# A change to a kernel

A Trainium2 kernel in Tile. Each change is traced through the code before it is run; then its result is given, and at the end why.

## The inputs

From the reference program:

~~~python
D_MODEL = 1024
BATCH = 1
SEQ = 512
DEPTH = 2
RWKV_WIDTH = D_MODEL // 2
RWKV_HEAD_DIM = 64
RWKV_HEADS = RWKV_WIDTH // RWKV_HEAD_DIM
W_LORA = 64
A_LORA = 64
G_LORA = 128
RWKV_PROJ = 3 * RWKV_WIDTH + W_LORA + A_LORA + G_LORA
RWKV_NORM_EPS = 64e-5
POOL_WINDOWS = (2, 4, 8, 16)
POOL_GROUPS = len(POOL_WINDOWS)
POOL_WIDTH = D_MODEL // 2
POOL_GROUP_DIM = POOL_WIDTH // POOL_GROUPS
EVEN_PROJ = RWKV_PROJ + POOL_WIDTH
CONV_CHANNELS = D_MODEL // 2
CONV_WIDTH = 31
RET_WIDTH = D_MODEL // 2
RET_HEAD_DIM = 64
RET_HEADS = RET_WIDTH // RET_HEAD_DIM
RET_CHUNK = 128
ROPE_BASE = 10000.0
ODD_PROJ = 2 * CONV_CHANNELS + 4 * RET_WIDTH
MIX_WIDTH = D_MODEL
MOE_GROUPS = 4
EXPERTS_PER_GROUP = 8
N_EXPERTS = MOE_GROUPS * EXPERTS_PER_GROUP
TOP_K_IN_GROUP = 2
D_EXPERT = 128
ALPHA = (2.0 * DEPTH) ** 0.25
BETA = (8.0 * DEPTH) ** -0.25
LN_EPS = 1e-5
kernel_name = "hybrid_rwkv7_pool_conformer_retention_hmoe"
_first_inputs = setup_inputs
~~~

The reference program's inputs, by name, type and shape:

~~~text
x: float32 [1, 512, 1024]
ev_w_in: float32 [1, 1024, 2304]
ev_mu: float32 [1, 1792]
ev_w0: float32 [1, 512]
ev_w2: float32 [1, 64, 512]
ev_a0: float32 [1, 512]
ev_a2: float32 [1, 64, 512]
ev_g2: float32 [1, 128, 512]
ev_k_k: float32 [1, 512]
ev_k_a: float32 [1, 512]
ev_r_k: float32 [1, 8, 64]
ev_lnx_g: float32 [1, 512]
ev_lnx_b: float32 [1, 512]
ev_pool_w: float32 [1, 4, 128, 128]
ev_pool_scale: float32 [1, 512]
ev_w_out: float32 [1, 1024, 1024]
od_w_in: float32 [1, 1024, 3072]
od_conv_w: float32 [1, 31, 512]
od_conv_b: float32 [1, 512]
od_cln_g: float32 [1, 512]
od_cln_b: float32 [1, 512]
od_gn_g: float32 [1, 512]
od_gn_b: float32 [1, 512]
od_w_out: float32 [1, 1024, 1024]
ln_mix_g: float32 [2, 1024]
ln_mix_b: float32 [2, 1024]
rg_w: float32 [2, 1024, 4]
rg_b: float32 [2, 4]
re_w: float32 [2, 1024, 32]
re_b: float32 [2, 32]
e_w1: float32 [2, 32, 1024, 128]
e_w3: float32 [2, 32, 1024, 128]
e_w2: float32 [2, 32, 128, 1024]
ln_ffn_g: float32 [2, 1024]
ln_ffn_b: float32 [2, 1024]
~~~

## The kernel

This version passes the check below. Parts that the changes do not touch are left out, as marked.

~~~python
import math
from contextlib import ExitStack
import concourse.bass as bass
import concourse.tile as tile
from concourse import mybir
from concourse.masks import make_identity
from concourse._compat import with_exitstack
F32 = mybir.dt.float32
F32R = mybir.dt.float32r
BF16 = mybir.dt.bfloat16
I32 = mybir.dt.int32
AF = mybir.ActivationFunctionType
OP = mybir.AluOpType
AX = mybir.AxisListType
PSUM = bass.MemoryType.PSUM
DRAM = bass.MemoryType.DRAM
D = 1024
S = 512
NT = S // 128
KT = D // 128
ALPHA = 4.0 ** 0.25
LN_EPS = 1e-5
RWKV_EPS = 64e-5
EM05 = math.exp(-0.5)
MANUAL = True
class Flow:
    HOP = {"PE": 0.2, "V": 0.13, "A": 0.2, "G": 0.13, "D": 0.0}
    def __init__(self, nc, slack=0.0, lead=1.1):
        self.nc, self.slack, self.lead = nc, slack, lead
        self.free = {e: 0.0 for e in ("PE", "V", "A", "G", "D")}
        self.made, self.used, self.rings, self.place, self.rooms, self.log = {}, {}, {}, {}, {}, []
        self.version = 0
        self.done = set()
        self.columns, self.warm = {}, {0: False}
        self.pe, self.V, self.A, self.G, self.D = (
            Flow.Engine(self, n, e) for n, e in (("PE", nc.tensor), ("V", nc.vector), ("A", nc.scalar), ("G", nc.gpsimd),
                                                 ("D", nc.sync)))
    class Engine:
        def __init__(self, flow, name, engine):
            self.flow, self.name, self.engine = flow, name, engine
        def __getattr__(self, op):
            f = getattr(self.engine, op)
            def call(*args, **kw):
                r = f(*args, **kw)
                self.flow.note(self.name, op, args, kw, r)
# ... lines 46 to 52 stand in the diff
        if e == "PE":
            n = math.prod(out.shape[1:])
# ... lines 55 to 71 stand in the diff
        out, ins = (kw["out"] if "out" in kw else aps[0]), []
        for v in aps:
            if v is not out:
                ins.append(v)
        t0 = self.free["D" if op == "dma_start" else e]
        for v in ins:
            t0 = max(t0, self.at(v, e))
        k = out.tensor.name
        if k not in self.made:
            n, ring = self.enter(out.tensor)
            bufs = out.tensor.bufs or out.tensor.tag_meta.bufs
            if n >= bufs:
                t0 = max(t0, self.used.get(ring[n - bufs], 0.0) + 0.1)
# ... lines 85 to 91 stand in the diff
        self.made[k] = (ready, d)
        self.used[k] = max(self.used.get(k, 0.0), ready)
        for v in ins:
            k = v.tensor.name
            self.used[k] = max(self.used.get(k, 0.0), t1)
        self.log.append((e, op, t0, t1, r, getattr(self, 'cur', '-')))
    def enter(self, tensor):
        ring = self.rings.setdefault(tensor.tag, [])
        if tensor.name not in self.place:
            self.place[tensor.name] = len(ring)
            ring.append(tensor.name)
        return self.place[tensor.name], ring
    TICK, enough = 3.4133, 3300
    def is_warm(self, k):
        return k > 0 and self.columns.get(k - 1, 0.0) >= self.enough
    def clocked(self, t, c, out, lhs, op):
        passes = 1 if op == "transpose" or lhs.dtype != F32 else 2
        cols = passes * math.prod(out.shape[1:]) * lhs.shape[0] / 128
        left = c
        while left > 1e-9:
            k = int(t / self.TICK + 1e-9)
            rate = 1.0 if self.is_warm(k) else 0.5
            d = min(left / rate, (k + 1) * self.TICK - t)
            self.columns[k] = self.columns.get(k, 0.0) + cols * d * rate / c
            left -= d * rate
            t += d
        return t
    def at(self, v, e):
        t, s = self.made.get(v.tensor.name, (0.0, "D"))
        if s == e:
            return t + (0.0 if e == "PE" else 0.06 if e == "A" else 0.127)
        return t + self.HOP[s] + (0.16 if e == "PE" else 0.0)
    def wait(self, *keys):
        while not set(keys) <= self.done:
            yield None
    def take(self, pool, shape, name, bufs):
        taken = self.rooms.setdefault(name, [])
        while len(taken) >= bufs and not taken[-bufs]:
            yield None
        t = pool.tile(shape, F32, name=name)
        self.enter(t.tensor)
        taken.append(False)
        self.version += 1
        return t, (taken, len(taken) - 1)
    def give(self, room):
        room[0][room[1]] = True
        self.version += 1
    def run(self, streams):
        state = [[g, None] for g in streams]
        for st in state:
            st[1] = next(st[0])
        while state:
            best, moved = None, False
            k, part = divmod(self.free["PE"], self.TICK)
            short = self.columns.get(k, 0.0) < self.enough * self.lead * part / self.TICK
            for st in sorted(state, key=lambda st: not (short and st[0].__name__ == "dense")):
                while st[1] is None:
                    n = len(self.done), self.version
                    try:
                        st[1] = next(st[0])
                    except StopIteration:
                        state.remove(st)
                        moved = True
                        break
                    if st[1] is None and n == (len(self.done), self.version):
                        break
                    moved = True
                if st[1] is None:
                    continue
                e, needs = st[1]
                t = max([self.free[e]] + [self.at(v, e) for v in needs])
                if best is None or t < best[0] - self.slack:
                    best = t, st
            if best is None:
                if not moved:
                    raise RuntimeError("every stream is blocked")
                continue
            st = best[1]
            self.cur = st[0].__name__
            try:
# ... lines 172 to 208 left out
class Kernel:
# ... lines 210 to 230 left out
        self.xp = self.ctx.enter_context(self.tc.tile_pool(name="xp", bufs=1))
# ... lines 232 to 239 left out
    def mixer0(self):
        nc, tc, a = self.nc, self.tc, self.a
        flow = self.flow = Flow(nc)
        V, G, A, PE = flow.V, flow.G, flow.A, flow.pe
# ... lines 244 to 246 left out
        with ctx:
            enter = ctx.enter_context
            sp = enter(tc.tile_pool(name="m0", bufs=1))
# ... lines 250 to 256 left out
            py = enter(tc.tile_pool(name="py", bufs=1, space=PSUM))
# ... lines 258 to 277 left out
                    raws[n] = wp.tile([128, nk, m], F32, name="wr")
                    flow.D.dma_start(raws[n], w[128 * r0:128 * (r0 + nk), c0:c0 + m].rearrange("(k p) c -> p k c", p=128))
            def halve(raw, eng, e):
                hi = wp.tile(list(raw.shape), F32R, name="wh")
                lo = wp.tile(list(raw.shape), F32R, name="wl")
                nk, n = raw.shape[1:]
# ... lines 284 to 342 left out
            bank = lambda pool, shape, name: flow.take(pool, [128] + shape, name, 2)
# ... lines 344 to 351 left out
            def unit(parts):
# ... lines 353 to 356 left out
                for k, (lhs, rhs) in enumerate(parts):
# ... lines 358 to 366 left out
            def dense():
                for n, job in enumerate(jobs):
# ... lines 369 to 376 left out
                    else:
                        left = pT if job[0] == "p" else yT
                        for t, h in tokens(job[2]):
                            ts = slice(128 * t, 128 * t + 128)
                            c = slice(0, 512) if job[2] is not None else slice(512 * h, 512 * h + 512)
                            yield from unit([([q[:, k, ts] if left is pT else q[k][:, ts] for q in left],
                                              [w[:, i, c] for w in wt]) for i, k in enumerate(job[1])])
# ... lines 384 to 386 left out
            def evacuate():
                n, begun = -1, set()
                for job in jobs:
                    if not isinstance(job, int):
                        for t, h in tokens(job[2]):
# ... lines 392 to 394 left out
                            xs = self.x[:, t, 512 * h:512 * h + 512]
                            V.scalar_tensor_tensor(xs, xs, 1.0 if (t, h) in begun else ALPHA, units[n], op0=OP.mult, op1=OP.add)
# ... lines 397 to 431 left out
            def product(needs, shape, f, e):
                ps, room = yield from bank(pm, shape, "pm")
# ... lines 434 to 444 left out
            def prep():
                for i in range(4):
# ... lines 447 to 455 left out
                    flow.give(room)
# ... lines 457 to 462 left out
                    flow.give(room)
# ... lines 464 to 494 left out
                    flow.give(room)
# ... lines 496 to 509 left out
                    flow.give(room)
# ... lines 511 to 516 left out
                    flow.give(room)
# ... lines 518 to 522 left out
            def across(ps, lhsT, rhs, out="p", **kw):
                kw = kw or dict(start=True, stop=True)
                for c in range(4):
                    for s in range(2):
                        for h in range(2):
                            p = h ^ s
                            i, o = (H2[h], H2[p]) if out == "p" else (H2[p], H2[h])
                            mm(ps[h if out == "p" else p][o:o + 64, c], lhsT(c, h, p)[i:i + 64], rhs(c, h, p)[i:i + 64], **kw)
            mk = lambda n: masks[:, n, :].unsqueeze(1).to_broadcast([128, 4, 64])
            idb = self.idc.unsqueeze(1).to_broadcast([128, 4, 64])
            def pair(shape):
                out = []
                for _ in range(2):
                    out.append((yield from bank(pi, shape, "pi")))
                return out
            def solve():
                for i in range(4):
# ... lines 540 to 544 left out
                    by = d["by"] = dp.tile([128, 2, 4, 2, 64], F32, name="by")
# ... lines 546 to 549 left out
                    for h, (ps, room) in enumerate(pss):
# ... lines 551 to 557 left out
                        flow.give(room)
# ... lines 559 to 572 left out
                    for lev in range(1, 6):
                        X = []
                        for g in range(2):
                            ps, room = yield from bank(pi, [4, 64], "pi")
# ... lines 577 to 580 left out
                            flow.give(room)
                            if lev + 2 < 6:
                                level_mask(lev + 2, g, G)
                        for g in range(2):
                            ps, room = yield from bank(pi, [4, 64], "pi")
# ... lines 586 to 593 left out
                            flow.give(room)
                    yield from wait(("side", i))
                    aa, wu = d["aa"], []
                    for h in range(2):
                        ps, room = yield from bank(pi, [4, 2, 64], "pi")
# ... lines 599 to 606 left out
                        flow.give(room)
# ... lines 608 to 614 left out
                    for p, (ps, room) in enumerate(pss):
# ... lines 616 to 619 left out
                        flow.give(room)
# ... lines 621 to 633 left out
                    for p, (ps, room) in enumerate(pss):
                        yield "V", (ps,)
                        V.tensor_tensor(N[:, :, p], ps, pcol[:, :, p:p + 1].to_broadcast([128, 4, 64]), op=OP.mult)
                        flow.give(room)
                    done.add(("in", i))
            def side():
                for i in range(4):
# ... lines 641 to 658 left out
                    flow.give(room)
# ... lines 660 to 663 left out
                    flow.give(room)
# ... lines 665 to 668 left out
                    flow.give(room)
# ... lines 670 to 675 left out
                    for _ in range(2):
                        pss.append((yield from bank(pm, [4, 2, 64], "pm")))
                    yield "PE", (d["kt"], ar)
                    across([ps for ps, _ in pss], lambda c, h, p: k8[:, 2 * c + p], lambda c, h, p: ar[:, :, 2 * c + p])
                    for h, (ps, room) in enumerate(pss):
# ... lines 681 to 684 left out
                        flow.give(room)
# ... lines 686 to 690 left out
                    flow.give(room)
# ... lines 692 to 694 left out
                    flow.give(room)
# ... lines 696 to 699 left out
            def states():
                for i in range(4):
# ... lines 702 to 722 left out
                    for c in range(1, 8):
                        if c < 7:
                            ps, room = yield from bank(pm, [64], "pm")
# ... lines 726 to 730 left out
                            flow.give(room)
# ... lines 732 to 744 left out
            def heads():
                for i in range(4):
# ... lines 747 to 761 left out
                    G.tensor_tensor(rs, rs, self.nhalf.unsqueeze(2).to_broadcast([128, 2, 4]), op=OP.pow)
# ... lines 763 to 779 left out
                    flow.give(room)
# ... lines 781 to 791 left out
            def pools():
                for g in range(4):
# ... lines 794 to 810 left out
                    flow.give(room)
# ... lines 812 to 820 left out
            def room(pool, name):
                def take(shape):
                    t, r = yield from bank(pool, shape, name)
                    return t, lambda: flow.give(r)
# ... lines 825 to 827 left out
    def mixer1(self):
        nc, tc, a, x = self.nc, self.tc, self.a, self.x
        flow = self.flow = Flow(nc)
        V, G, A, PE = flow.V, flow.G, flow.A, flow.pe
        mm = PE.matmul
        ctx = ExitStack()
        with ctx:
            enter = ctx.enter_context
            wp = enter(tc.tile_pool(name="w1", bufs=2))
            bp = enter(tc.tile_pool(name="b1", bufs=2))
            sp = enter(tc.tile_pool(name="m1", bufs=1))
            pp = enter(tc.tile_pool(name="pp1", bufs=2, space=PSUM))
            pt = enter(tc.tile_pool(name="pt1", bufs=2, space=PSUM))
# ... lines 841 to 845 left out
                    ("qkv", 4), ("qkv", 5), ("gr", 0), ("gr", 1), ("oc", 0), ("oc", 1), ("or", 0), ("or", 1)]
            shapes = {"conv": lambda i: (W, 0, KT, ((512 + 128 * i, 128), (128 * i, 128))),
                      "qkv": lambda i: (W, 0, KT, ((1024 + 256 * i, 256),)),
                      "gr": lambda i: (W, 0, KT, ((2560 + 256 * i, 256),)),
                      "oc": lambda h: (Wo, 0, 4, ((512 * h, 512),)),
                      "or": lambda h: (Wo, 4, 4, ((512 * h, 512),))}
            raws, halved = {}, {}
            def fetch(n):
                if n < len(jobs):
                    w, r, nk, cols = shapes[jobs[n][0]](jobs[n][1])
                    raws[n] = wp.tile([128, nk, sum(m for _, m in cols)], F32, name="wr")
                    c0 = 0
                    for c, m in cols:
                        flow.D.dma_start(raws[n][:, :, c0:c0 + m],
                                         w[128 * r:128 * (r + nk), c:c + m].rearrange("(k p) c -> p k c", p=128))
                        c0 += m
            fetch(0)
            vec = sp.tile([128, 36], F32, name="vec1")
            nc.sync.dma_start(vec, a["c_odd"])
            cb, clg, clb, gng, gnb = (vec[:, 4 * i:4 * i + 4] for i in range(5))
            lfg, lfb = vec[:, 20:28], vec[:, 28:36]
            cwr = sp.tile([31, 512], F32, name="cwr")
            nc.sync.dma_start(cwr, a["od_conv_w"][0])
            fetch(1)
            rows = sp.tile([128, 2, D], F32, name="rows", tag="sgr")
            for i, n in enumerate(("ln_ffn_g", "ln_ffn_b")):
                nc.sync.dma_start(rows[:, i], a[n][0].unsqueeze(0).to_broadcast([128, D]))
            cs = sp.tile([128, NT, 2, 32], F32, name="cs")
            nc.sync.dma_start(cs, a["c_rot"])
            dm = sp.tile([128, 8, 128], F32, name="dm")
            nc.sync.dma_start(dm, a["c_decay"])
            xz = sp.tile([128, 4, 128], F32, name="xz")
            nc.sync.dma_start(xz, a["c_xi"])
            ze = sp.tile([128, 12], F32, name="ze")
            nc.sync.dma_start(ze, a["c_zeta"])
            xT = self.x_room()
            acc = [sp.tile([128, S], F32, name=f"acc{i}") for i in range(4)]
            qkv = [sp.tile([128, 3, 512], F32, name=f"qkv{t}") for t in range(NT)]
            cw = sp.tile([128, 4, 31], F32, name="cw")
            mc, mr, us, rn, units, sgr = [], {}, {}, {}, [], []
            done, wait = flow.done, flow.wait
            bank = lambda pool, shape, name: flow.take(pool, [128] + shape, name, 2)
            def weights():
                for n in range(len(jobs)):
                    if n >= 2:
                        yield from wait(("wdone", n - 2))
                    raw = raws.pop(n)
                    hi = wp.tile(list(raw.shape), F32R, name="wh")
                    lo = wp.tile(list(raw.shape), F32R, name="wl")
                    cuts = [slice(0, raw.shape[1] // 2), slice(raw.shape[1] // 2, raw.shape[1])]
                    for k in cuts:
                        yield "A", (raw,)
                        A.copy(hi[:, k], raw[:, k])
                    for i, k in enumerate(cuts):
                        e = "V" if n < 3 and i else "G"
                        yield e, (hi,)
                        (V if e == "V" else G).tensor_tensor(lo[:, k], raw[:, k], hi[:, k].bitcast(F32), op=OP.subtract)
                    halved[n] = hi, lo
                    done.add(("w", n))
                    fetch(n + 2)
            def join(t):
                xs = x[:, t, :]
                st = bp.tile([128, 2, 6], F32, name=f"jst{t}", bufs=1)
                for h in range(2):
                    yield "V", (xs,)
                    V.bn_stats(st[:, h, :], xs[:, 512 * h:512 * h + 512])
                mv = bp.tile([128, 2], F32, name=f"jmv{t}", bufs=1)
                V.bn_aggr(mv, st.rearrange("p a b -> p (a b)"))
                rs = bp.tile([128, 1], F32, name=f"jrs{t}", bufs=1)
                V.tensor_scalar(rs, mv[:, 1:2], LN_EPS, None, op0=OP.add)
                yield "G", (rs,)
                G.tensor_tensor(rs, rs, self.nhalf, op=OP.pow)
                yield "V", (rs,)
                nm = bp.tile([128, 1], F32, name=f"jnm{t}", bufs=1)
                V.scalar_tensor_tensor(nm, mv[:, 0:1], -1.0, rs, op0=OP.mult, op1=OP.mult)
                yield "A", (nm,)
                A.activation(xs, xs, AF.Identity, scale=rs, bias=nm)
                for g in range(2):
                    ps, room = yield from bank(pt, [4, 128], "pt")
                    yield "PE", (xs,)
# ... lines 926 to 932 stand in the diff
                        c = 4 * g + k
                        if g:
                            V.tensor_scalar(xf[:, k], ps[:, k], lfg[:, c:c + 1], lfb[:, c:c + 1], op0=OP.mult, op1=OP.add)
                        else:
                            A.activation(xf[:, k], ps[:, k], AF.Identity, scale=lfg[:, c:c + 1], bias=lfb[:, c:c + 1])
                    flow.give(room)
                    ts = slice(128 * t, 128 * t + 128)
                    yield "A", (xf,)
                    A.copy(xT[0][g][:, :, ts], xf)
# ... lines 942 to 947 stand in the diff
            def affine():
                yield from wait("xT")
                for t in range(NT):
                    for i, op in enumerate((OP.mult, OP.add)):
                        yield "G", (x, rows)
                        G.tensor_tensor(x[:, t, :], x[:, t, :], rows[:, i], op=op)
                    done.add(("xn", t))
            def kernels():
                ps, room = yield from bank(pt, [4, 31], "pt")
                yield "PE", (cwr,)
                for i in range(4):
                    PE.transpose(ps[:, i, :], cwr[:, 128 * i:128 * i + 128], self.ident[:31, :31])
                yield "V", (ps,)
                V.tensor_copy(cw, ps)
                flow.give(room)
                done.add("cw")
            def taps(ids):
                yield from wait("cw")
                for i in ids:
                    yield from wait(("u", i))
                    u = us[i]
                    yield "V", (u,)
                    V.tensor_scalar(acc[i], u[:, 30:], cw[:, i, 30:31], cb[:, i:i + 1], op0=OP.mult, op1=OP.add)
                    for j in range(30):
                        yield "V", (acc[i],)
                        V.scalar_tensor_tensor(acc[i], u[:, j:j + S], cw[:, i, j:j + 1], acc[i], op0=OP.mult, op1=OP.add)
                    done.add(("conv", i))
            def unit(parts, n=S):
                k0 = len(units)
                if k0 >= 2:
                    yield from wait(("read", k0 - 2))
                ps = None
                for k, (lhs, rhs) in enumerate(parts):
                    yield "PE", (lhs[0], lhs[1], rhs[0], rhs[1])
                    if ps is None:
                        ps = pp.tile([128, n], F32, name="pp")
                        units.append(ps)
                    for p, q in ((0, 0), (0, 1), (1, 0)):
                        mm(ps, lhs[p], rhs[q], start=k == 0 and p + q == 0, stop=k == len(parts) - 1 and p == 1)
                done.add(("unit", k0))
            def dense():
                wts = {}
                for n, (what, i) in enumerate(jobs):
                    yield from wait(("w", n))
                    wt = halved.pop(n)
                    if what == "qkv":
                        for t in range(NT):
                            yield from wait(("xT", t))
                            ts = slice(128 * t, 128 * t + 128)
                            yield from unit([([q[k // 4][:, k % 4, ts] for q in xT], [w[:, k, :] for w in wt]) for k in range(KT)], 256)
                    elif what in ("conv", "gr"):
                        yield from wait("xT")
                        for j in range(2):
                            yield from unit([([w[:, k, 128 * j:128 * j + 128] for w in wt], [q[k // 4][:, k % 4, :] for q in xT])
                                             for k in range(KT)])
                        if (what, i) == ("gr", 1):
                            done.add("x^T")
                    elif what == "oc":
                        for t in range(NT):
                            yield from wait("mc")
                            ts = slice(128 * t, 128 * t + 128)
                            yield from unit([([m[:, k, ts] for m in mc], [w[:, k, :] for w in wt]) for k in range(4)])
                        if i:
                            done.add("room")
                    else:
                        wts[i] = wt
                        if not i:
                            continue
                        for t in range(NT):
                            yield from wait(("mr", t))
                            for h in range(2):
                                yield from unit([([m[:, k] for m in mr[t]], [w[:, k, :] for w in wts[h]]) for k in range(4)])
                            done.add(("mr out", t))
                    done.add(("wdone", n))
            def rotate(ps, dst, t):
                src = ps.rearrange("p (h j e) -> p h j e", h=4, j=2)
                d4 = dst.rearrange("p (h j e) -> p h j e", h=4, j=2)
                cosb = cs[:, t, 0].unsqueeze(1).to_broadcast([128, 4, 32])
                sinb = cs[:, t, 1].unsqueeze(1).to_broadcast([128, 4, 32])
                tmp = bp.tile([128, 4, 2, 32], F32, name="rot")
# ... lines 1028 to 1034 left out
            def evacuate():
                n = 0
                for what, i in jobs:
                    if what == "or" and not i:
                        continue
                    for j in range({"qkv": 4, "conv": 2, "gr": 2, "oc": 4, "or": 8}[what]):
# ... lines 1041 to 1051 left out
                        elif what == "conv":
                            if not j:
# ... lines 1054 to 1056 left out
                                u = us[i] = bp.tile([128, 30 + S], F32, name="u")
# ... lines 1058 to 1071 left out
                        else:
# ... lines 1073 to 1075 left out
                            xs = x[:, t, 512 * h:512 * h + 512]
                            V.scalar_tensor_tensor(xs, xs, ALPHA if what == "oc" else 1.0, ps, op0=OP.mult, op1=OP.add)
# ... lines 1078 to 1081 left out
            def conv_norm():
                yield from wait(*(("conv", i) for i in range(4)))
                for t in range(NT):
                    ts = slice(128 * t, 128 * t + 128)
                    ps, room = yield from bank(pt, [512], "pt")
# ... lines 1087 to 1090 left out
                    st = bp.tile([128, 6], F32, name="cst")
                    V.bn_stats(st, ps)
                    mv = bp.tile([128, 2], F32, name="cmv")
                    V.bn_aggr(mv, st)
                    rs = bp.tile([128, 1], F32, name="crs")
                    V.tensor_scalar(rs, mv[:, 1:2], LN_EPS, None, op0=OP.add)
                    yield "G", (rs,)
                    G.tensor_tensor(rs, rs, self.nhalf, op=OP.pow)
                    yield "V", (rs,)
                    cn = bp.tile([128, 4, 128], F32, name="cn")
                    V.tensor_scalar(cn.rearrange("p i c -> p (i c)"), ps, mv[:, 0:1], rs, op0=OP.subtract, op1=OP.mult)
                    flow.give(room)
                    ps, room = yield from bank(pt, [4, 128], "pt")
# ... lines 1104 to 1109 left out
                    flow.give(room)
# ... lines 1111 to 1117 left out
                    (V if e == "V" else G).tensor_tensor(mc[1][:, i], acc[i], mc[0][:, i].bitcast(F32), op=OP.subtract)
                done.add("mc")
            def retention():
                R = None
                dmh = dm.rearrange("p (i g) t -> p g i t", g=2)
                for n in range(NT):
                    yield from wait(("qkv", n))
                    q, k, v = (qkv[n][:, j] for j in range(3))
                    qT = bp.tile([128, 4, 128], F32, name="qT")
                    kT = bp.tile([128, 4, 128], F32, name="kT")
                    ps, room = yield from bank(pt, [4, 128], "pt")
# ... lines 1129 to 1133 left out
                    if n:
                        yield "V", (ps,)
                        qx = bp.tile([128, 4, 128], F32, name="qx")
                        V.tensor_tensor(qx, ps, xz, op=OP.mult)
                    flow.give(room)
                    ps, room = yield from bank(pt, [4, 128], "pt")
# ... lines 1140 to 1144 left out
                    flow.give(room)
                    if n < NT - 1:
                        yield "G", (k,)
                        kz = bp.tile([128, 8, 64], F32, name="kz")
# ... lines 1149 to 1151 left out
                    for g in range(2):
                        pss.append((yield from bank(ps_, [4, 128], "ps")))
# ... lines 1154 to 1159 left out
                    for g in range(2):
                        yield "V", (pss[g][0],)
                        sc = bp.tile([128, 4, 128], F32, name="sc")
                        V.tensor_tensor(sc, pss[g][0], dmh[:, g], op=OP.mult)
                        flow.give(pss[g][1])
# ... lines 1165 to 1176 left out
                    if n < NT - 1:
                        pk, room = yield from bank(ps_, [4, 64], "ps")
# ... lines 1179 to 1183 left out
                        Rn = bp.tile([128, 4, 64], F32, name="R")
# ... lines 1185 to 1189 left out
                        flow.give(room)
# ... lines 1191 to 1193 left out
                    st = bp.tile([128, 8, 6], F32, name="rst")
                    mv = bp.tile([128, 8, 2], F32, name="rmv")
# ... lines 1196 to 1202 left out
                    rs = bp.tile([128, 8], F32, name="rrs")
                    V.tensor_scalar(rs, mv[:, :, 1], LN_EPS, None, op0=OP.add)
                    yield "G", (rs,)
                    G.tensor_tensor(rs, rs, self.nhalf.to_broadcast([128, 8]), op=OP.pow)
                    rn[n] = bp.tile([128, 4, 2, 64], F32, name="rn")
# ... lines 1208 to 1215 left out
            def ret_norm():
                for n in range(NT):
# ... lines 1218 to 1221 left out
                    ps, room = yield from bank(pt, [4, 128], "pt")
# ... lines 1223 to 1227 left out
                    yr = bp.tile([128, 4, 128], F32, name="yr", bufs=1)
                    for i in range(4):
                        A.activation(yr[:, i], ps[:, i], AF.Identity, scale=gng[:, i:i + 1], bias=gnb[:, i:i + 1])
                    flow.give(room)
                    yield "V", (yr,)
                    V.tensor_tensor(yr, yr, sgr[0][:, :, ts], op=OP.mult)
                    mr[n] = [bp.tile([128, 4, 128], F32R, name=f"mr{j}") for j in range(2)]
# ... lines 1235 to 1239 left out
            def room(pool, name):
                def take(shape):
                    t, r = yield from bank(pool, shape, name)
                    return t, lambda: flow.give(r)
                return take
            begin = self.start(1, flow, bp, room(pt, "pt"), room(ps_, "ps"))
            flow.run([*(join(t) for t in range(NT)), *begin, ret_norm(), conv_norm(), retention(), evacuate(), kernels(), taps((0, 2)), taps((1, 3)), weights(),
                      affine(), dense()])
    def moments(self, pool, x):
# ... lines 1249 to 1256 left out
        nc.gpsimd.tensor_tensor(rs, rs, self.nhalf, op=OP.pow)
# ... lines 1258 to 1272 left out
    def start(self, L, flow, pool, turn, sums):
        a, x = self.a, self.x
        V, G, A, PE = flow.V, flow.G, flow.A, flow.pe
# ... lines 1276 to 1278 left out
        def ready():
            yield from wait("room")
            st["xt"] = self.xp.tile([128, 2, KT, 128], F32, name="x1")
            w13 = self.xp.tile([128, KT, 2, 128], F32, name="x2")
# ... lines 1283 to 1298 left out
            ps, give = yield from sums([2, 36])
# ... lines 1300 to 1310 left out
            give()
            done.add("router")
        def norms(t):
            yield from wait(("x", t))
            xs = x[:, t, :]
            ms = pool.tile([128, 2, 6], F32, name=f"lst{t}")
            for h in range(2):
                yield "V", (xs,)
                V.bn_stats(ms[:, h, :], xs[:, 512 * h:512 * h + 512])
# ... lines 1320 to 1324 left out
            G.tensor_tensor(rs, rs, self.nhalf, op=OP.pow)
# ... lines 1326 to 1332 left out
            A.activation(xs, xs, AF.Identity, scale=rs, bias=nm)
            A.dma_start(self.xd[128 * t:128 * t + 128, :], xs)
        def logits(t):
# ... lines 1336 to 1339 left out
            for g in range(2):
                ps, give = yield from turn([4, 128])
# ... lines 1342 to 1347 left out
                give()
            done.add(("turned", t))
            ps, give = yield from sums([36])
# ... lines 1351 to 1356 left out
            give()
# ... lines 1358 to 1362 left out
    def moe(self, L, last):
        nc, tc, a, x = self.nc, self.tc, self.a, self.x
        V, G, A = nc.vector, nc.gpsimd, nc.scalar
        mm = nc.tensor.matmul
        ctx = ExitStack()
        with ctx:
            enter = ctx.enter_context
            sp = enter(tc.tile_pool(name="e", bufs=1))
            bp = enter(tc.tile_pool(name="eb", bufs=2))
# ... lines 1372 to 1374 left out
            pt = enter(tc.tile_pool(name="pt", bufs=2, space=PSUM))
# ... lines 1376 to 1387 left out
            rows = [r[:, D * i:D * i + D] for r in room for i in range(2)]
# ... lines 1389 to 1391 left out
            def load_rows(i):
                n = ("ln_mix_g", "ln_mix_b", "ln_ffn_g", "ln_ffn_b")[i]
                nc.sync.dma_start(rows[i], a[n][L].unsqueeze(0).to_broadcast([128, D]))
# ... lines 1395 to 1406 left out
            def small(name, *shape, dt=F32):
                return sp.tile([128] + list(shape), dt, name=name)
# ... lines 1409 to 1451 left out
            def digits(c, w0, w1, oh, dst):
                n, m = w1 - w0, oh.shape[-1]
# ... lines 1454 to 1463 left out
            def slots(dst, p):
                n = dst.shape[-1]
# ... lines 1466 to 1470 left out
            def table(dst, oh, src, w0, w1, parts=2):
                m = oh.shape[-1]
# ... lines 1473 to 1529 left out
            def columns(xrows, xt=None, groups=(0, 1)):
                xt = xt or bp.tile([128, KT, 128], F32, name="xt")
                for g in groups:
                    ps = pt.tile([128, 4, 128], F32, name="pt")
# ... lines 1534 to 1543 left out
            def hidden(xt, ws, gate):
# ... lines 1545 to 1548 left out
                hs = bp.tile([128, 128], F32, name="hs")
# ... lines 1550 to 1552 left out
            def down(hs):
                ps = ph.tile([128, 128], F32, name="pth", tag="ph")
                nc.tensor.transpose(ps, hs, self.ident)
                hT = bp.tile([128, 128], F32, name="hT")
                A.copy(hT, ps)
                return hT
            def outputs(hT, ws):
                yh = bp.tile([128, D], F32R, name="yh", bufs=4)
                yl = bp.tile([128, D], F32R, name="yl", bufs=4)
                for half in range(2):
                    ps = py.tile([128, 512], F32, name="py")
                    h = slice(512 * half, 512 * half + 512)
# ... lines 1565 to 1568 left out
            def places(tok):
                P = bp.tile([128, S], F32R, name="P", bufs=4)
                V.tensor_scalar(P, it, tok, None, op0=OP.is_equal)
                return P
            def combine(parts, t, half, scale, total=None):
                ps = pr.tile([128, 512], F32, name="pcm", tag="pr")
                ops = [(P, y) for P, ys in parts for y in ys]
                for n, (P, y) in enumerate(ops):
                    mm(ps, P[:, 128 * t:128 * t + 128], y[:, 512 * half:512 * half + 512],
                       start=n == 0, stop=n == len(ops) - 1)
                xs = x[:, t, 512 * half:512 * half + 512]
                V.scalar_tensor_tensor(xs, xs, scale, ps, op0=OP.mult, op1=OP.add, accum_out=total)
# ... lines 1581 to 1616 left out
                yield
                V.tensor_tensor(ob, ob, pf, op=OP.add)
                yield
                V.tensor_scalar(pf, pf, 0.0, None, op0=OP.is_gt)
                V.tensor_tensor(ob, ob, pf, op=OP.mult)
                yield
                V.tensor_scalar(ob, ob, -1.0, None, op0=OP.add)
                V.tensor_scalar(pq, pi, 31, None, op0=OP.bitwise_and)
                yield
                V.tensor_copy(pf, pq)
                slots(poh[..., :32], pf)
                yield
                i32 = i64[:, :32]
                slots(tmp, ob)
                eo = ev
                for c in range(2):
                    digits(c, 0, 5, tmp, eo)
                    yield
                to = pr.tile([128, 5, 8], F32, name="pro", tag="pr")
                yield from table(to, poh[..., :32], eo, 0, 5, 4)
                xo, ko = tokens("io", to, 8)
                go = small("go", 8)
                V.tensor_reduce(go, to[:, 2:5].rearrange("p w e -> p e w"), axis=AX.X, op=OP.add)
                yield
                be = small("be", 32, 32)
                V.tensor_tensor(be, inc.unsqueeze(1).to_broadcast([128, 32, 32]),
                                i32.unsqueeze(2).to_broadcast([128, 32, 32]), op=OP.is_le)
                bf = small("bf", 32)
                V.tensor_reduce(bf, be, axis=AX.X, op=OP.add)
                yield
                V.tensor_scalar(bf, bf, 31.0, None, op0=OP.min)
                bi = small("bi", 32, dt=I32)
                V.tensor_copy(bi, bf)
                yield
                ovf.update(xo=xo, ko=ko, go=go, bi=bi, tot=tot)
            def block_expert(n):
                return nc.values_load(ovf["bi"][0:1, n:n + 1], engines=[mybir.EngineType.SP], min_val=0, max_val=31)
            self.mark('exp')
            todo, parts, ovf = [], [], {}
            more = overflow()
            def some(n):
                for _ in range(n):
                    if todo:
                        combine(*todo.pop(0))
                    if p >= 4:
                        next(more, None)
            xt = columns(xg[0])
            for p in range(16):
                ws, wq = wq[:2], wq[2:]
                hs = hidden(xt, ws, gs[:, p:p + 1])
                if p + NG < 16:
                    fetch(p + NG, xi[:, p + NG:p + NG + 1])
                P = places(tk[:, p:p + 1])
                if p < 2:
                    for t in (2 * p, 2 * p + 1):
                        G.tensor_tensor(x[:, t, :], x[:, t, :], rows[0], op=OP.mult)
                        G.tensor_tensor(x[:, t, :], x[:, t, :], rows[1], op=OP.add)
                if p < 15:
                    xt = columns(xg[(p + 1) % NG], None, (0,))
                some(1)
                hT = down(hs)
                if p < 15:
                    columns(xg[(p + 1) % NG], xt, (1,))
                some(3)
                parts.append((P, outputs(hT, ws)))
                wq += [load_expert(e) for e in (2 * p + 7, 2 * p + 8) if e < 32]
                if len(parts) == 2:
                    todo += [(parts, t, h, 1.0 if p > 1 else ALPHA) for t in range(NT) for h in range(2)]
                    parts0, parts = parts, []
            xo, ko, go, bi, tot = (ovf[n] for n in ("xo", "ko", "go", "bi", "tot"))
            wq = [load_expert(block_expert(n)) for n in range(4)]
            fetch(0, xo[:, 0:1])
            while todo and not last:
                combine(*todo.pop(0))
            manual.close()
            def finish(t, sums):
                xs = x[:, t]
                nm, ss, rs = (bp.tile([128, 1], F32, name=n) for n in ("fnm", "fss", "frs"))
                V.scalar_tensor_tensor(nm, sums[:, 0:1], sums[:, 1:2], mean, op0=OP.add, op1=OP.mult)
                A.activation(bp.tile([128, D], F32, name="fsq", bufs=1), xs, AF.Square, bias=nm, accum_out=ss)
# ... lines 1697 to 1707 stand in the diff
                    V.scalar_tensor_tensor(xs, xs, nm, rows[2], op0=OP.add, op1=OP.mult)
                    yield
                    cut = (0, 512, D) if t == 3 else (0, D)
                    for c0, c1 in zip(cut, cut[1:]):
                        V.scalar_tensor_tensor(xs[:, c0:c1], xs[:, c0:c1], rs, rows[3][:, c0:c1], op0=OP.mult, op1=OP.add)
                        nc.sync.dma_start(self.out[0, 128 * t:128 * t + 128, c0:c1], xs[:, c0:c1])
# ... lines 1714 to 1720 stand in the diff
                    if steps:
                        g = steps.pop(0)
                        if next(g, 0) is None:
                            steps.append(g)
                while steps:
                    g = steps.pop(0)
                    if next(g, 0) is None:
                        steps.append(g)
            if last:
                mean = small("mean", 1)
                V.memset(mean, -1.0 / D)
            self.mark('ovf')
            nov = nc.values_load(tot[0:1, 0:1], min_val=0, max_val=28)
            with tc.If(nov > 0) as some_more:
                xt = columns(xg[0])
                P = places(ko[:, 0:1])
                hs = hidden(xt, wq, go[:, 0:1])
                early = 2 if last else NT
                for job in todo[:1]:
                    combine(*job)
                hT = down(hs)
                for job in todo[1:2 * early]:
                    combine(*job)
                more = [(P, outputs(hT, wq))]
                quads = nc.values_load(tot[0:1, 1:2], min_val=0, max_val=7)
                with tc.If(quads > 1):
                    xc = small("xc", 1, dt=I32)
                    kc = small("kc", 1)
                    gt = small("gt", 1)
                    ec = small("ec", 4, dt=I32)
                    with tc.For_i(1, quads, 1) as i:
                        V.tensor_copy(xc, xo[:, bass.ds(i, 1)])
                        V.tensor_copy(kc, ko[:, bass.ds(i, 1)])
                        V.tensor_copy(gt, go[:, bass.ds(i, 1)])
                        V.tensor_copy(ec, bi.rearrange("p (q j) -> p q j", j=4)[:, bass.ds(i, 1)].rearrange("p o j -> p (o j)"))
                        fetch(0, xc)
                        for j in range(4):
                            e = nc.values_load(ec[0:1, j:j + 1], engines=[mybir.EngineType.SP], min_val=0, max_val=31)
                            self.load_expert(L, e, wq[j], nc.sync.dma_start)
                        quad = [(places(kc), outputs(down(hidden(columns(xg[0]), wq, gt)), wq))]
                        for t in range(NT):
                            for half in range(2):
                                combine(quad, t, half, 1.0)
                rest([more if t < early or not last else parts0 + more for t in range(NT)])
            if last:
                with some_more.Else():
                    rest([parts0] * NT)
def constants():
    import numpy as np
    c = {}
    s = np.arange(64)[:, None]
    t = np.arange(64)[None, :]
    m = np.zeros((8, 64, 64), np.float32)
    m[0] = (s // 2 == t // 2) & (s < t)
    for lev in range(1, 6):
        b = 1 << lev
        m[lev] = (s // (2 * b) == t // (2 * b)) & (s // b < t // b)
    m[6] = s < t
    m[7] = s <= t
    c["c_masks"] = np.concatenate([m, m], 1).transpose(1, 0, 2).copy()
    inv = np.zeros((4, 16), np.float32)
    for g in range(4):
        inv[g] = 1.0 / np.minimum(np.arange(16) + 1, 2 << g)
    c["c_invc"] = np.broadcast_to(inv, (128, 4, 16)).copy()
    c["c_id64"] = np.tile(np.eye(64, dtype=np.float32), (2, 1))
    p = np.arange(128)
    half = 32
    inv = 10000.0 ** (-np.arange(half, dtype=np.float32) / np.float32(half))
    ang = np.arange(S, dtype=np.float32)[:, None] * inv.astype(np.float32)[None, :]
    rot = np.stack([np.cos(ang), np.sin(ang)], 1).astype(np.float32)
    c["c_rot"] = rot.reshape(NT, 128, 2, half).transpose(1, 0, 2, 3).copy()
    lgm = np.log1p(-np.exp2(-5.0 - np.arange(8)))
    i = np.arange(128)
    dd = i[None, :] - i[:, None]
    dec = np.where(dd[None] >= 0, np.exp(np.maximum(dd, 0)[None] * lgm[:, None, None]), 0.0) * 0.125
    c["c_decay"] = dec.transpose(1, 0, 2).astype(np.float32).copy()
    xi = np.exp((i + 1.0)[None, :] * lgm[:, None]).reshape(4, 2, 128)
    c["c_xi"] = np.repeat(xi.transpose(1, 0, 2), 64, axis=0).astype(np.float32).copy()
    ze = np.zeros((128, 12), np.float64)
    ze[:, :8] = np.exp((127.0 - i)[:, None] * lgm[None, :]) * 0.125
# ... lines 1801 to 1840 left out
def kernel(**inputs):
# ... lines 1842 to 1848 left out
    for name, v in {**inputs, **constants(), **layouts(inputs)}.items():
        v = _np.ascontiguousarray(v)
        arrays[f"in_{name}_dram"] = v
        aps[name] = nc.dram_tensor(f"in_{name}_dram", v.shape, _mybir.dt.from_np(v.dtype), kind="ExternalInput").ap()
# ... lines 1853 to 1857 left out
~~~

## The check

Each version is built for the chip and then run in the instruction-level simulator with its race detector on. The run must end, and the outputs must be finite and agree with the reference within bounds. A version can fail by a data race, a semaphore race, a deadlock, NaN or inf, wrong values, a read of memory that it has not written, or a refusal by the build. The simulator fills memory that was never written with NaN and refuses most reads of bytes that still belong to an earlier tile. Tile gives a tile its slot at its first write; tiles of one tag take their slots in the order in which the code first writes them, while other ready work may be reordered; a deadlock over slots is found when the kernel is built. The race detector takes semaphore waits and drains, with what follows from them, as order. Queue order serves between TensorE's matmuls and transposes, except in the row-tile case below; on another engine it does not order a compute instruction's write after an earlier compute instruction's read, whatever the distance. It also counts as data races, when nothing orders them, two engines on one PSUM bank and 32-partition quadrant, reads included; two matmuls from different row tiles of one tiling mode into one bank and quadrant; and two Pool instructions in which different Q7 cores both read or both write the same 16 partitions, the cores being counted from each operand's start partition. A wait on an engine's compute instruction covers its earlier compute instructions. Most reads of SBUF or PSUM bytes last written under another tensor's name are refused, padding included.

## Change 1, to the kernel above

~~~diff
--- before.py
+++ after.py
@@ -46,7 +46,7 @@
                 return r
             return call
     @staticmethod
-    def cost(e, op, out, ins):
+    def cost(e, op, out, ins, alu=None):
         n = max(math.prod(t.shape[1:]) for t in (out, *ins))
         if e == "D":
             return math.prod(out.shape) * 4 / 355e3
@@ -55,17 +55,21 @@
             if op == "transpose":
                 return 0.107
             if ins[0].dtype == F32:
-                return max(0.027 + n / 1200, 0.08) if ins[0].shape[0] <= 64 and out.shape[0] <= 64 else n / 600
+                narrow = ins[0].shape[0] <= 64 and out.shape[0] <= 64
+                return max(n / 1200, 0.064) if narrow else max(n / 600, 0.137)
             return n / 2330
+        scalars = any(math.prod(t.shape[1:]) == 1 for t in ins) and n > 1
         if e == "V":
             if op == "reciprocal":
                 return 0.066 + 0.0063 * n
             fast = op in ("tensor_scalar", "tensor_copy") and ins[0].space == bass.MemoryType.SB
-            return 0.066 + n / (1700 if fast else 960)
+            return (0.126 if scalars else 0.066) + n / (1700 if fast else 960)
         if e == "A":
-            return (0.2 if len(ins) > 1 else 0.06) + n / 1200
+            return (0.24 if len(ins) > 1 else 0.14 if scalars else 0.07) + n / 1170
         if op == "memset":
             return n / 1150
+        if alu == OP.pow:
+            return 0.3 + 0.165 * n
         return 0.07 + n / (445 if op == "tensor_tensor" else 1050)
     def note(self, e, op, args, kw, r):
         aps = [v for v in (*args, *kw.values()) if isinstance(v, bass.AP)]
@@ -85,7 +89,7 @@
         else:
             t0 = max(t0, self.used.get(k, 0.0) if not (e == "PE" and k in self.made) else 0.0)
         d = "D" if op == "dma_start" else e
-        c = self.cost(d, op, out, ins)
+        c = self.cost(d, op, out, ins, kw.get("op"))
         t1 = self.clocked(t0, c, out, ins[0], op) if e == "PE" else t0 + c
         self.free[d] = t1
         ready = t1 + (2.0 if d == "D" else 0.0)
@@ -926,7 +930,7 @@
                     for k in range(4):
                         c = 128 * (4 * g + k)
                         PE.transpose(ps[:, k], x[:, t, c:c + 128], self.ident)
-                    xf = bp.tile([128, 4, 128], F32, name="xf")
+                    xf, used = yield from bank(bp, [4, 128], "xf")
                     e = "V" if g else "A"
                     yield e, (ps,)
                     for k in range(4):
@@ -942,6 +946,7 @@
                     e = "G" if g else "V"
                     yield e, (xT[0][g],)
                     (G if g else V).tensor_tensor(xT[1][g][:, :, ts], xf, xT[0][g][:, :, ts].bitcast(F32), op=OP.subtract)
+                    flow.give(used)
                 done.add(("xT", t))
                 if t == NT - 1:
                     done.add("xT")
@@ -1697,11 +1702,11 @@
                 yield
                 V.tensor_scalar(rs, ss, 1.0 / D, LN_EPS, op0=OP.mult, op1=OP.add)
                 G.tensor_tensor(rs, rs, self.nhalf, op=OP.pow)
-                if t < 2:
+                if not t:
                     V.tensor_tensor(nm, nm, rs, op=OP.mult)
                     A.activation(xs, xs, AF.Identity, scale=rs, bias=nm)
                     yield
-                    (V if t else G).tensor_tensor(xs, xs, rows[2], op=OP.mult)
+                    G.tensor_tensor(xs, xs, rows[2], op=OP.mult)
                     G.tensor_tensor(xs, xs, rows[3], op=OP.add)
                     nc.sync.dma_start(self.out[0, 128 * t:128 * t + 128, :], xs)
                 else:
@@ -1714,7 +1719,7 @@
             def rest(parts):
                 sums = [bp.tile([128, 2], F32, name=f"fsum{t}") for t in range(NT)]
                 ends, steps = [], []
-                for n, (t, half) in enumerate(((0, 0), (1, 0), (0, 1), (1, 1), (2, 0), (2, 1), (3, 0), (3, 1))):
+                for n, (t, half) in enumerate(((0, 0), (0, 1), (1, 0), (1, 1), (2, 0), (2, 1), (3, 0), (3, 1))):
                     combine(parts[t], t, half, 1.0, sums[t][:, half:half + 1] if last else None)
                     if last and half:
                         steps.append(finish(t, sums[t]))
~~~

### Trace

**1. The hunks, in order.**
- `cost` gains `alu=None`. The constants for narrow and wide fp32 matmuls, for Vector operations with a `[P,1]` input, for all Scalar operations, and for Pool `pow` change. No buffer is touched.
- `note` passes `kw.get("op")` to `cost`.
- `join` in `mixer1`: `xf` now comes from `yield from bank(bp, [4, 128], "xf")`, with `flow.give(used)` after the subtract. This touches pool `b1`, two slots.
- `finish` in `moe`: token tile t=1 moves from the Scalar/Vector/Pool path to the `else` path. This touches `x[:, 1]`, `fnm`, `frs`, `rows[2]` and `rows[3]`.
- `rest`: the first four combine jobs become (0,0),(0,1),(1,0),(1,1). This touches `fsum0`, `fsum1` and PSUM tag `pr`.

**2. Can the new `cost` code raise an exception?** `n = max(... for t in (out, *ins))` already includes `out`, so an instruction without inputs such as `memset` is handled. `scalars = any(...)` is False for empty `ins`. `fast` still tests the op name before it evaluates `ins[0].space`. PE returns before `scalars`, and the DMA case returns earlier still. `alu == OP.pow` compares None with an enum member when there is no `op` keyword. A caller without the fifth argument gets the default. This closes at `def cost(e, op, out, ins, alu=None)`.

**3. What do the new costs change in the emitted program?** The result `c` feeds only `t1`, `self.free`, `made`, `used` and `columns`, which `run` uses to pick the next stream. Semaphores come from Tile's tracking of accesses, so another emission order does not remove an edge between dependent accesses. The values stay those of each generator's own order, plus the explicit `wait` keys. What can depend on order is slot use: a third tile of a two-slot tag, first written before the first tile's last reader has been emitted, can make a cycle if that reader stands behind the waiting write on an in-order queue and the other slot does not come free.

**4. Which shared tag in `mixer1` is exposed to that?** Four `join(t)` streams each write `xf` twice, eight tiles on two slots. With the old line nothing stopped join(2) from writing a third `xf` before join(0)'s subtract was emitted. The new `take` is the guard: `while len(taken) >= bufs and not taken[-bufs]: yield None`.
- First trips: join(0) takes #0 and join(1) takes #1, so `taken` is [F,F]. join(2) waits on #0.
- Middle: join(0) runs its copy and subtract and gives #0, so `taken` is [T,F]. #2 is handed out, giving [T,F,F].
- #3 needs #1 given. At most two tiles are ungiven at any time.
- Last: #7 needs #5 given.

A given tile has had its writers, the Scalar copy and the subtract all emitted, because `flow.give(used)` follows the subtract, the last use of `xf`.

**5. Could first writes leave the take order, say #0, #2, #1?** Yes: join(1) may hold #1 unwritten while join(2) writes #2. Tile assigns the slot at the first write from a free pool. At #2's write only #0 (finished) and #2 are placed. At #1's write #0 is finished, so its slot can be released. At #3's write #1 has been given and its slot can return. The number of unfinished placed tiles never exceeds two, so a free slot is always reachable from instructions already emitted.

**6. Does holding `pt` while waiting for `xf` make a cycle?** A join takes `ps` from `pt`, transposes, then asks for `xf`. Any holder of `xf` already holds its own `ps`, and needs only the operations on `ps`, the copy to `xT[0][g]` and the subtract. It takes no further room before `give(used)`, and the g=1 trip asks for `pt` only after that. The wait order is therefore pt, then xf, then nothing. Two joins may hold both `pt` slots waiting for `xf`, but the `xf` holders then finish without `pt`. `run` polls the waiting streams again on every pass. No cycle arises here.

**7. Is the tile itself the same?** `take` builds `pool.tile(shape, F32, name=name)` with shape `[128] + [4, 128]`, the old shape and dtype, in the same pool with bufs 2. `bank` is assigned before any join runs. SBUF does not grow. All four columns `xf[:, k]` are written before `A.copy(..., xf)`, so no unwritten byte is read.

**8. Other tags under the new order.** `wr`/`wh`/`wl` are guarded by `wait(("wdone", n - 2))`, and `pp` by `wait(("read", k0 - 2))`. `qT`, `kT`, `sc`, `cn`, `rot` and `yr` are each written in one stream. `jst{t}`, `jmv{t}`, `jrs{t}` and `jnm{t}` have their own names per t. The waits around `u`, `rn` and `mr`, and most of `mixer0`'s tiles, are in omitted lines, so their safety under the new order cannot be confirmed here.

**9. Is the `else` path right for t=1?** `nm` is (s0+s1)·(−1/D), minus the mean. The path computes `(x + nm) * rows[2]`, then `* rs + rows[3]`. The old path computed `rs*x + nm*rs`, then the gain and bias. These are the same value up to rounding. For t=1 `cut` is `(0, D)`, one operation and one DMA over all 1024 columns. `nm` and `rs` are [128,1] fp32 scalars in SBUF, which the Trainium skill allows for the Vector engine, and both tensor inputs start at partition 0. `nm` is no longer multiplied by `rs`, as this path needs.

**10. Do both halves of `fsum{t}` exist when `finish(t)` reads them?** Jobs run (0,0),(0,1),(1,0),(1,1),(2,0),(2,1),(3,0),(3,1). `steps.append(finish(t, ...))` occurs at half 1, always after half 0 of that t. The column index is `half:half + 1`, so both columns are written.

**11. Do the two-slot tags `fnm`, `fss` and `frs` survive the new interleaving?** Each `finish` has three segments. By n:
- 1: F0a. 2: F0b. 3: F0c, with F1 queued.
- 4: F1a. 5: F1b, with F2 queued. 6: F2a. 7: F1c, with F3 queued.
- Drain: F2b, F3a, F2c, F3b, F3c.

F2's first `fnm` write, at n=6, needs F0, which ended at n=3. F3's, in the drain, needs F1, which ended at n=7. `frs` is written in the b segments: F2b follows the end of F0, and F3b the end of F1. `fsq` has one slot and no reader. No cycle.

**12. The `early` split.** `todo[:1]` and `todo[1:2 * early]` with early=2 together cover t=0 and t=1, and `rest` then adds only `more` there and `parts0 + more` for t≥2. This is indexed by t, not by position, so the reordered jobs still add each contribution once.

**13. Weighing.** The riskiest new access is the `xf` first write under four interleaved joins. It is closed by `not taken[-bufs]` together with `flow.give(used)` after the last reader. What remains is a slot cycle, found by the build, in an unguarded tag of an omitted part once the new costs reorder streams. No printed line shows one. The forecast is a pass.

Verdict before the run: it passes the check (chance of passing: 82 in 100).

### Result

The version passed the check.

## Why change 1 passed

A near version deadlocked:

~~~text
DeadlockException: Deadlock detected!
Tile xf_6130 (needed by I-6135, InstTensorScalarPtr from kernel.py::44) is waiting for a slot of tag 'xf' (without tag= or offset=, a tile's tag is its name) of pool 'b1' (bufs=2); all of that tag's slots are held by xf_6103, xf_6119.
Tile wr_6182 (needed by I-6183, InstDMACopy from kernel.py::44) is waiting for a slot of tag 'wr' (without tag= or offset=, a tile's tag is its name) of pool 'w1' (bufs=2); all of that tag's slots are held by wr_6012, wr_6018.
[cut]
~~~

From that version to this one:

~~~diff
--- before.py
+++ after.py
@@ -931,5 +931,5 @@
                         c = 128 * (4 * g + k)
                         PE.transpose(ps[:, k], x[:, t, c:c + 128], self.ident)
-                    xf = bp.tile([128, 4, 128], F32, name="xf")
+                    xf, used = yield from bank(bp, [4, 128], "xf")
                     e = "V" if g else "A"
                     yield e, (ps,)
@@ -947,4 +947,5 @@
                     yield e, (xT[0][g],)
                     (G if g else V).tensor_tensor(xT[1][g][:, :, ts], xf, xT[0][g][:, :, ts].bitcast(F32), op=OP.subtract)
+                    flow.give(used)
                 done.add(("xT", t))
                 if t == NT - 1:
~~~

The place most likely to break was the two-slot tag `xf`. The four `join(t)` streams write eight tiles of that tag in all. The cost edits change which stream `run` picks, and so the order in which the code writes first uses.

In the near version `xf` was a plain `bp.tile`. It stopped with `xf_6130` waiting while `xf_6103` and `xf_6119` held both slots. Nothing there kept a third join from emitting its first write before an earlier join had emitted its copy and subtract. Likely a reader of a held tile stood behind the waiting write on an in-order queue; the message names the holders but not that reader. The `wr_6182` wait is likely downstream, since the differing lines do not touch `wr` and the version with them builds.

In this version `take` holds a stream back with `while len(taken) >= bufs and not taken[-bufs]`. `flow.give(used)` comes only after the subtract, the last reader. A third tile is therefore handed out only when the tile two places earlier has all its readers emitted, so its release rests on instructions that precede the new write. A join holding `xf` takes no further room before giving it back, so the guard adds no cycle.

The rule comes from the code and from the check's statement that slots go by first write.

On a chip. No chip run of this version is shown, and a pass in the simulator leaves that open.

The trace in hindsight. The forecast was right. Step 4 decided it: it named the missing guard on `xf` and the two lines that supply it; steps 5 and 6 closed the out-of-order first write and the `pt` hold.

Recounted: eight `xf` tiles on two slots; `finish` order at n=1 to 7 and in the drain as step 11 gives it; (0,0) to (3,1) writes both `fsum` columns before each `finish`.

Step 8 gives a wrong reason for `wr`: `fetch(2)` and `fetch(3)` run before any `wdone` wait, and what protects `wr` is that `fetch(n + 2)` follows the readers of `wr` n in the one `weights` stream. Step 8 also rested on left-out lines (`u`, `rn`, `mr` and much of `mixer0`), and the pass settles that doubt for the simulator's build. The kernel before the change has the older `xf` line with the old costs and passes the check, so that line deadlocks only under the changed emission order.

To carry over. When a change to a cost model reorders interleaved streams under `manual_schedule`, check each shared tag with fewer slots than tiles: a new tile should be first written only after the last use of the tile whose slot it needs has been emitted.
